# A change to a kernel

A Trainium2 kernel in Tile. Each change is traced through the code before it is run; then its result is given, and at the end why.

## The inputs

From the reference program:

~~~python
D_MODEL = 1024
BATCH = 1
SEQ = 256
DEPTH = 1
CONV_DIM = 512
CONV_WIDTH = 3
NSA_HEADS = 8
NSA_KV_GROUPS = 2
NSA_HPG = NSA_HEADS // NSA_KV_GROUPS
NSA_HEAD_DIM = 64
NSA_DIM = NSA_HEADS * NSA_HEAD_DIM
CMP_LEN = 32
CMP_STRIDE = 16
CMP_HIDDEN = 256
SLC_LEN = 64
SLC_TOPN = 8
SLC_FORCE_BONUS = 1e6
WINDOW = 512
NSA_QBLOCK = 64
GDN_HEADS = 4
GDN_HEAD_DIM = 128
GDN_DIM = GDN_HEADS * GDN_HEAD_DIM
GDN_CONV = 4
GDN_CHUNK = 64
N_BRANCH = 3
BRANCH_DIM = 512
IN_SPLITS = (3 * CONV_DIM, NSA_DIM, 6 * NSA_KV_GROUPS * NSA_HEAD_DIM, 3 * NSA_HEADS, 3 * GDN_DIM, GDN_DIM, GDN_HEADS, GDN_HEADS)
D_IN = 3 * CONV_DIM + NSA_DIM + 6 * NSA_KV_GROUPS * NSA_HEAD_DIM + 3 * NSA_HEADS + 4 * GDN_DIM + 2 * GDN_HEADS
MOE_GROUPS = 4
EXPERTS_PER_GROUP = 8
N_EXPERTS = MOE_GROUPS * EXPERTS_PER_GROUP
TOPK_IN_GROUP = 2
EXPERT_FF = 512
MOE_BLOCK = 256
RMS_EPS = 1e-6
NEG_INF = -1e30
DEPTH_2 = 4
N_MIXERS = 4
N_A = (DEPTH_2 + 3) // 4
N_B = (DEPTH_2 + 2) // 4
N_D = DEPTH_2 // 4
def setup_inputs(seed=0):
    out = dict(first_inputs(seed))
    for name, value in second_inputs(seed + 1).items():
        if name != "x":
            out[name + "_2"] = value
    return out
def setup_inputs(seed=0):
    import zlib
    import numpy as np
    out = dict(_drawn_inputs(seed))
    spreads = {}
    factors = {'nsa_qk_gain': 5.988,
     'cmp_pe': 8.0,
     'gdn_out_gain': 4.898,
     'b_gate': 8.0,
     'b_router_group': 5.395,
     'b_router_expert': 4.738,
     'ada_b_2': 5.105,
     'mlstm_norm_2': 8.0,
     'swa_sinks_2': 8.0,
     'hgrn_lower_bounds_2': 6.007,
     'hgrn_norm_2': 8.0,
     'diff_norm_2': 8.0}
    for name, (base, spread) in spreads.items():
        noise = np.random.default_rng([zlib.crc32(name.encode()), seed]).standard_normal(out[name].shape)
        drawn = base * np.exp(spread * noise) if base else spread * noise
        out[name] = __import__('jax').numpy.asarray(drawn.astype(out[name].dtype))
    for name, factor in factors.items():
        out[name] = (out[name] * factor).astype(out[name].dtype)
    return out
~~~

## The kernel

This version passes the check below. Parts that the changes do not touch are left out, as marked.

~~~python
import math
from contextlib import ExitStack
import numpy as np
import concourse.bass as bass
import concourse.tile as tile
from concourse import mybir
F32 = mybir.dt.float32
F32R = mybir.dt.float32r
BF16 = mybir.dt.bfloat16
I32 = mybir.dt.int32
AF = mybir.ActivationFunctionType
ALU = mybir.AluOpType
AX = mybir.AxisListType
PSUM = bass.MemoryType.PSUM
D = 1024
FFN = 2816
NFC = FFN // 256
# ... lines 18 to 35 left out
class Cols:
    def __init__(self):
        self.at, self.parts, self.n = {}, [], 0
    def add(self, name, a):
        self.at[name] = (self.n, a.shape[1])
# ... lines 41 to 110 left out
        same = (q // (2 * b)) == (f32 // (2 * b))
# ... lines 112 to 114 left out
        same = (p // (2 * b)) == (f // (2 * b))
# ... lines 116 to 141 left out
def pack(I):
    import ml_dtypes
    I = {k: np.asarray(v) for k, v in I.items()}
    A = {"x": I["x"].reshape(2, 128, D).transpose(1, 0, 2)}
# ... lines 146 to 150 left out
    at = {"cv": cv.at, "rv": rv.at, "cf": cf.at, "cb": cb.at, "cn": cn.at}
# ... lines 152 to 158 left out
    cols = [2840 + np.arange(1536),
# ... lines 160 to 178 left out
    A["cw2"] = np.concatenate([_kc(np.concatenate([w2[k], w2[k]], 1)).reshape(128, 256) for k in range(2)], 1)
    A["wr"] = _kc(np.concatenate([I["w_router_group"][0], I["w_router_expert"][0]], 1)).reshape(128, 288)
    eg, eu, ed = I["w_expert_gate"][0], I["w_expert_up"][0], I["w_expert_down"][0]
    n = 32
    gu = np.stack([eg, eu], 1).reshape(n, 2, 2, 4, 128, 512).transpose(0, 1, 2, 4, 3, 5).reshape(n, 4, 128, 2048)
    dn = ed.reshape(n, 2, 2, 128, D).transpose(0, 1, 3, 2, 4).reshape(n, 2, 128, 2048)
    A["we"] = np.concatenate([gu, dn], 1).reshape(16, 2, 6, 128, 2048).transpose(0, 2, 1, 3, 4).reshape(192, 128, 2048)
    ada = []
    for i in range(4):
        for s in range(2):
            ada.append(_blocks(I["ada_w_2"][i, s], 4, 512))
    A["ada"] = np.concatenate(ada, 0)
    ffn = []
    for i in range(4):
        wi, wo = I["ffn_w_in_2"][i], I["ffn_w_out_2"][i]
        g, u, d = _pieces(wi[:, :FFN], 256), _pieces(wi[:, FFN:], 256), _rows(wo, 2)
        ffn.append(np.stack([g, u, d], 1).reshape(-1, 128, 2048))
# ... lines 196 to 205 stand in the diff
    A["sw"] = _pieces(I["swa_w_in_2"][0][:, np.concatenate([sp, np.arange(1024, 1280)])], 256)
    A["swo"] = _rows(I["swa_w_out_2"][0][sp], 2)
    A["hw"] = _pieces(I["hgrn_w_in_2"][0], 256)
    A["hwo"] = _rows(I["hgrn_w_out_2"][0], 2)
    A["dw"] = _pieces(I["diff_w_in_2"][0], 256)
# ... lines 211 to 227 stand in the diff
            nc.sync.dma_start(out=self.x[:, 0], in_=A["x"][:, 0])
        self.const("cf", F32)
        if "x" in A:
            nc.sync.dma_start(out=self.x[:, 1], in_=A["x"][:, 1])
        self.const("cv", F32)
        self.ident = self.c("cf", "ident")
        self.ones = self.cst.tile([128, 128], F32, name="ones")
        nc.vector.memset(self.ones, 1.0)
        k = self.cst.tile([128, 8], F32, name="kc")
        self.K = {}
        for j, v in enumerate((-0.5, 1e-6, 4e-6, 512e-6, 0.5 * math.log(1.0 / 128))):
            nc.vector.memset(k[:, j:j + 1], v)
            self.K[v] = k[:, j:j + 1]
        self.flip = 0
    def late_consts(self):
        nc = self.nc
        n = self.A["rv"].shape[1]
        self.T["rv"] = self.cst.tile([128, n], F32, name="rv")
        nc.sync.dma_start(out=self.T["rv"], in_=self.A["rv"].to_broadcast([128, n]))
        self.const("cb", BF16)
        self.cond = self.cst.tile([128, 8, 32], F32, name="cond")
        nc.gpsimd.memset(self.cond, 0.0)
        cs = self.cst.tile([128, 8], F32, name="condt")
# ... lines 251 to 257 stand in the diff
        self.T[n] = t
    def pool(self, ctx, name, bufs, **kw):
        return ctx.enter_context(self.tc.tile_pool(name=name, bufs=bufs, reuse_waits="tile", **kw))
    def c(self, t, name):
        o, n = self.at[t][name]
        return self.T[t][:, o:o + n]
    def bank(self, tag="b"):
        return self.ps.tile([128, 512], F32, name="ps" + tag, tag=tag, bufs={"a": 2, "b": 3, "c": 3}[tag])
# ... lines 266 to 268 left out
    def copy(self, out, in_, scale=None):
        nc = self.nc
        self.flip ^= 1
        if self.flip:
            nc.scalar.activation(out, in_, AF.Copy, scale=1.0 if scale is None else scale)
        elif scale is None:
            nc.vector.tensor_copy(out, in_)
        else:
            nc.vector.tensor_scalar(out, in_, scale, None, op0=ALU.mult)
    def rpow(self, out, in_, scale, eps, n):
        nc = self.nc
# ... lines 280 to 285 stand in the diff
            t = self.next_slot()
        self.nc.sync.dma_start(out=t, in_=self.A[name][i])
        return t
    def next_slot(self):
        self.turn ^= 1
        return self.slot("raw" if self.turn or not self.both else "raw2")
    def slot(self, tag):
        return self.ring.tile([128, 2048], F32, name=tag, tag=tag, bufs=4)
    def split_into(self, raw, hi, lo):
# ... lines 295 to 302 stand in the diff
            lo = self.wsp.tile([128, 1024], F32R, name="wlo", tag="wlo")
            self.split_into(raw[:, p * 1024:(p + 1) * 1024], hi, lo)
            w.append((hi, lo))
        return w
    @staticmethod
    def kview(w, k, n, a=0, b=None):
        per = 1024 // n
        o = (k % per) * n
        return [t[:, o + a:o + (n if b is None else b)] for t in w[k // per]]
    def mm3(self, out, l, r, start, stop):
        mm = self.nc.tensor.matmul
        mm(out, l[0], r[0], start=start, stop=False)
        mm(out, l[0], r[1], start=False, stop=False)
        mm(out, l[1], r[0], start=False, stop=stop)
    def sl(self, p, *ix):
        return tuple(t[ix] for t in p)
    def gemm_s(self, w, h):
        ps = self.bank()
        for m in range(2):
            for k in range(8):
                self.mm3(ps[:, m * 256:(m + 1) * 256], self.kview(w, k, 256, m * 128, (m + 1) * 128),
                         [t[:, k, :] for t in h], k == 0, k == 7)
        return ps.rearrange("p (m n) -> p m n", m=2)
    def gemm_m(self, w, h):
        ps = self.bank()
        for i in range(2):
            for k in range(8):
# ... lines 330 to 339 stand in the diff
        loops = [(k, i, f) for k in range(2) for i in range(2) for f in range(2)]
        if last:
            loops.sort(key=lambda a: a[1:])
        for k, i, f in loops:
            self.mm3(acc[i][f], [t[:, i * 128:(i + 1) * 128] for t in ch[k]],
                     self.kview(w, k, D, f * 512, (f + 1) * 512), first and k == 0, last and k == 1)
# ... lines 346 to 349 left out
    def put_halves(self, hl, f, gp=False):
        self.nc.scalar.activation(hl[0], f, AF.Copy)
        (self.nc.gpsimd if gp else self.nc.vector).tensor_tensor(hl[1], f, hl[0].bitcast(F32), ALU.subtract)
    def cols(self, t, z, a, c, hl, tags, keep=None):
        nc = self.nc
        banks = [self.bank(g).rearrange("p (k n) -> p k n", k=4) for g in tags]
        r = slice(t * 128, t * 128 + 128)
        for k in range(8):
            nc.tensor.transpose(banks[k // 4][:, k % 4], z[:, k * 128:(k + 1) * 128], self.ident)
        for q in range(2):
            ks = slice(4 * q, 4 * q + 4)
            f = keep[:, ks, r] if keep is not None else self.small.tile([128, 4, 128], F32, name="hf", tag="hf")
            for k in range(4):
                ps, ak = banks[q][:, k], a[:, 4 * q + k:4 * q + k + 1]
                ck = None if c is None else c[:, 4 * q + k:4 * q + k + 1]
                if k % 2 and c is None:
                    nc.scalar.activation(f[:, k], ps, AF.Copy, scale=ak)
                elif k % 2:
                    nc.scalar.activation(f[:, k], ps, AF.Identity, scale=ak, bias=ck)
                elif c is None:
                    nc.vector.tensor_scalar(f[:, k], ps, ak, None, op0=ALU.mult)
# ... lines 371 to 378 stand in the diff
    def rms_cols(self, x, z, scr, a, hl, tags, keep=None):
        nc = self.nc
        ss = self.small.tile([128, 2], F32, name="ss")
        rs = self.small.tile([128, 2], F32, name="rs")
        for i in range(2):
            s, r = ss[:, i:i + 1], rs[:, i:i + 1]
            nc.scalar.activation(scr, x[:, i], AF.Square, accum_out=s)
            self.rpow(r, s, 1.0 / D, 1e-6, 1)
            nc.vector.tensor_scalar(z[:, i], x[:, i], r, None, op0=ALU.mult)
            self.cols(i, z[:, i], a, None, hl, tags[i], keep)
    def small_proj(self, P, w, n, h, **kw):
        nc = self.nc
        ps = self.bank("c")[:n, :256]
# ... lines 392 to 397 left out
        for i in range(2):
            nc.tensor.transpose(pt[:, i], u[:, i * 128:(i + 1) * 128], self.ident[:n, :n])
        return pt
    def transposed(self, pairs):
        for out, in_ in pairs:
            self.nc.tensor.transpose(out, in_, self.ident)
    def mixer1(self):
        nc, A, c = self.nc, self.A, self.c
# ... lines 406 to 423 stand in the diff
                wk = lambda k: wc[:, k * 12 + ch:k * 12 + ch + 1]
                u, y, th = ps[:, m], P.tile([128, 256], F32, name="cy", tag="w1k", bufs=4), P.tile([128, 256], F32, name="cth", tag="w1k", bufs=4)
                nc.scalar.activation(y, u, AF.Copy, scale=wk(3))
                for s in (1, 2, 3):
                    nc.vector.scalar_tensor_tensor(y[:, s:], u[:, :256 - s], wk(3 - s), y[:, s:], op0=ALU.mult, op1=ALU.add)
                last = nc.scalar.activation(th, y, AF.Tanh, scale=0.5)
# ... lines 430 to 433 left out
        self.put_halves(swh, sw)
        ps = self.small_proj(P, swh, 32, h, tag="w1k", bufs=4)
# ... lines 436 to 442 left out
        rb = lambda n, k: c("rv", n).unsqueeze(1).to_broadcast([128, 2, k])
# ... lines 444 to 455 left out
        ps = self.gemm_s(self.weights("w1", 8), h)
        self.head_norm64(P, ps, kT, [c("cv", "qk_gain")[:, j:j + 1] for j in (2, 3)])
        vr = P.tile([128, 2, 256], F32, name="vr")
        ps = self.gemm_m(self.weights("w1", 9), h)
        self.copy(vr, ps)
        B = []
        for kvi in range(2):
            ps = self.gemm_s(self.weights("w1", 10 + kvi), h)
            Bt = P.tile([128, 16, 2, 16], F32, name=f"cB{kvi}", tag="p4", bufs=2)
# ... lines 465 to 533 left out
        acc = self.out_proj("wout", 0, 4, lambda k: [t[:, k] for t in mh])
        for i in range(2):
            for f in range(2):
                sl = slice(f * 512, (f + 1) * 512)
# ... lines 538 to 542 left out
        nc.scalar.activation(out, out, AF.Exp, scale=-1.0)
# ... lines 544 to 559 left out
    def rsqrt_cols(self, out, ps, scale, eps, after=None):
        nc = self.nc
        with self.tc.issue_after(self.ln_table(after).ins) if after is not None else ExitStack():
            nc.scalar.activation(out, ps, AF.Ln, scale=scale, bias=self.K[eps])
        nc.scalar.activation(out, out, AF.Exp, scale=-0.5)
    def head_norm64(self, P, ps, out, gain):
        nc = self.nc
        sq = P.tile([128, 2, 256], F32, name="hsq", tag="w2p", bufs=2)
# ... lines 568 to 570 left out
        rs = P.tile([128, 2, 256], F32, name="hrs", tag="w2p", bufs=2)
# ... lines 572 to 574 left out
    def compress(self, P, P2, B):
# ... lines 576 to 601 left out
        ps = self.bank("c")[:, :32]
# ... lines 603 to 606 left out
        sq = P.tile([128, 32], F32, name="ksq", tag="w1k", bufs=4)
        nc.vector.tensor_tensor(sq, kr, kr, ALU.mult)
        ps = self.bank("c")[:, :32]
        nc.tensor.matmul(ps, self.ones, sq, start=True, stop=True)
# ... lines 611 to 618 left out
        ps = self.bank("c")[:, :128]
# ... lines 620 to 627 left out
    def delta_rule(self, P, P2, G, beta, g, last):
# ... lines 629 to 634 left out
        for j in range(4):
            sq = P.tile([128, 512], F32, name="hsq", tag="w2g", bufs=2)
# ... lines 637 to 640 left out
            rs = P.tile([128, 512], F32, name="hrs", tag="w2g", bufs=2)
# ... lines 642 to 645 left out
        ps = self.bank("a")[:, :8]
# ... lines 647 to 663 left out
        nc.scalar.activation(E, E, AF.Exp, scale=-1.0)
# ... lines 665 to 667 left out
        be = P.tile([128, 4], F32, name="be")
# ... lines 669 to 673 left out
        at = big[2]
# ... lines 675 to 678 left out
        for i in range(2):
            sl = slice(i * 128, (i + 1) * 128)
# ... lines 681 to 694 left out
        for i in range(2):
            sl = slice(i * 128, (i + 1) * 128)
# ... lines 697 to 704 left out
        ps = self.bank("a").rearrange("p (h n) -> p h n", h=4)
# ... lines 706 to 709 left out
        ps = self.bank("a").rearrange("p (h n) -> p h n", h=4)
# ... lines 711 to 714 left out
        ps = self.bank("a").rearrange("p (h n) -> p h n", h=4)
# ... lines 716 to 719 left out
        ps = self.bank("a").rearrange("p (h n) -> p h n", h=4)
# ... lines 721 to 723 left out
        ps = self.bank("a").rearrange("p (h n) -> p h n", h=4)
# ... lines 725 to 739 left out
    def delta_out(self, P, o, h):
        nc, c = self.nc, self.c
        for j in range(2):
            pz = self.gemm_s(self.weights("w1", 12 + j), h)
            oj = o[:, 2 * j:2 * j + 2]
            sq = P.tile([128, 2, 256], F32, name="hsq", tag="w2g", bufs=2)
# ... lines 746 to 748 left out
            rs = P.tile([128, 2, 256], F32, name="hrs", tag="w2g", bufs=2)
# ... lines 750 to 768 left out
        mm = nc.tensor.matmul
# ... lines 770 to 813 left out
    def nsa(self, P, P2, qT, kT, vr, kc, vblk, ng):
        nc, c = self.nc, self.c
        y = qT
        mm = nc.tensor.matmul
        for i in range(2):
# ... lines 819 to 844 left out
            for br in range(2):
                for gi in range(2):
# ... lines 847 to 860 left out
                    for hh in range(4):
                        nc.scalar.activation(p4[:, hh, :nk * 128], p4[:, hh, :nk * 128], AF.Exp, bias=mx[:, hh:hh + 1],
                                             scale=2.0 ** -(4 * gi + hh + 1), accum_out=sm[:, hh:hh + 1])
# ... lines 864 to 878 left out
    def route(self, P, h, wr):
# ... lines 880 to 888 left out
        ps = self.bank()[:, :72].rearrange("p (i n) -> p i n", i=2)
        for i in range(2):
            nc.tensor.matmul(ps[:, i], lt[:, i * 128:(i + 1) * 128], c("cf", "eye64")[:, :36], start=True, stop=True)
        T = lambda name, *s: P.tile([128, *s], F32, name=name)
        V = nc.vector
        bc = lambda a, *s: a.to_broadcast([128, *s])
        bre = bc(c("rv", "b_re").unsqueeze(1), 2, 32)
        lg, le = T("lg", 2, 4), T("le", 2, 32)
# ... lines 897 to 943 left out
        gate, asg = T("gate", 2, 32), T("asg", 2, 32)
# ... lines 945 to 951 left out
        mm = nc.tensor.matmul
        ps = self.bank()[:, :96].rearrange("p (i n) -> p i n", i=3)
# ... lines 954 to 969 left out
        return rank, gate, ni
    def experts(self, P2, hrow, rank, gate):
        nc, c = self.nc, self.c
        mm = nc.tensor.matmul
# ... lines 974 to 980 stand in the diff
                for e in range(2):
# ... lines 982 to 984 left out
                    nc.vector.tensor_scalar(pg[:, i, s], io, r, gate[:, i, 2 * q + e:2 * q + e + 1], op0=ALU.is_equal, op1=ALU.mult)
# ... lines 986 to 988 left out
            nc.scalar.activation(ct, ps, AF.Copy)
# ... lines 990 to 1014 left out
            yd = P2.tile([128, D], F32, name="yd")
            py = [self.bank(), self.bank()]
            for d in range(2):
                for k in range(2):
                    for f in range(2):
                        for e in range(2):
                            w = W[8 + 2 * d + e].rearrange("p (k n) -> p k n", n=D)
# ... lines 1022 to 1025 left out
            for i in range(2):
                for f in range(2):
                    mm(acc[i][f], ct[:, i * 128:(i + 1) * 128], yd[:, f * 512:(f + 1) * 512], start=q == 0, stop=q == 15)
        for i in range(2):
            for f in range(2):
                sl = self.x[:, i, f * 512:(f + 1) * 512]
                nc.vector.tensor_tensor(sl, acc[i][f], sl, ALU.add)
# ... lines 1033 to 1039 stand in the diff
        nc.gpsimd.dma_start(out=wr.rearrange("p k n -> p (k n)"), in_=A["wr"])
        gn = P.tile([128, D], F32, name="gn")
        nc.gpsimd.dma_start(out=gn, in_=A["rb"][24:25].to_broadcast([128, D]))
        h = self.act.tile([128, 2, D], F32, name="hrow", tag="xl")
        hT = self.act.tile([128, 8, 256], F32, name="hT", tag="xh")
        self.rms_cols(self.x, h, P2.tile([128, D], F32, name="sqs", tag="yd"), c("cv", "norm_ffn"), None, ("cc", "bb"), hT)
        for i in range(2):
            nc.gpsimd.tensor_tensor(h[:, i], h[:, i], gn, ALU.mult)
        rank, gate, ni = self.route(P, hT, wr)
# ... lines 1049 to 1078 stand in the diff
            for k in range(4):
                mm(pc[:, k:k + 1], t[:, k * 128:(k + 1) * 128], self.ones[:, 0:1], start=True, stop=True)
            o = sc[:, 4 * n:4 * n + 4]
            nc.vector.scalar_tensor_tensor(o, pc, 0.0 if n < 2 else 1.0, c("cv", f"adab{i}{s}")[:, 4 * n:4 * n + 4],
                                           op0=ALU.add, op1=ALU.add)
        def row():
            g = self.ada[i, s][2][:, (n - 4) * 512:(n - 3) * 512]
            pb = self.bank(tag)
            mm(pb, self.ones, t, start=True, stop=True)
            nc.vector.scalar_tensor_tensor(g, pb, 1.0, g, op0=ALU.add, op1=ALU.add)
        return columns if n < 4 else row
    def modulation(self, i, s, lo=0, hi=6, tag="b", second=False):
        late = None
        for n in range(lo, hi):
            f = self.mod_slice(i, s, n, tag, second)
            if late is not None:
                late()
            late = f
        late()
    def norm_add(self, i, s, acc, nxt, tags=("bb", "bc")):
# ... lines 1099 to 1130 stand in the diff
                late = nl
                if t == 0:
                    a1, sh = self.ada[nxt][:2]
                    ac = P.tile([128, 2, 8], F32, name="lnac")
                    nc.vector.tensor_tensor(ac[:, 0], g, a1, ALU.mult)
# ... lines 1136 to 1145 stand in the diff
                    e = nc.gpsimd if nxt is not None or t == 0 else nc.vector
                    e.tensor_tensor(self.x[:, t, sl], r[:, t, sl], lg[:, sl], ALU.mult)
                    e.tensor_tensor(self.x[:, t, sl], self.x[:, t, sl], lb[:, sl], ALU.add)
                    if nxt is not None:
                        nc.scalar.activation(self.x[:, t, sl], self.x[:, t, sl], AF.Copy, scale=ALPHA)
                    elif "out" in A:
                        nc.sync.dma_start(out=A["out"][:, t, sl], in_=self.x[:, t, sl])
        ctx.close()
        return h
    def first_input(self):
        a1, sh = self.ada[0, 0][:2]
# ... lines 1157 to 1160 left out
    def alpha(self):
        for t in range(2):
            self.nc.scalar.activation(self.x[:, t], self.x[:, t], AF.Copy, scale=ALPHA)
    def ffn(self, i, h):
        nc = self.nc
        acc = self.accs()
        pend = None
        with ExitStack() as ctx:
            P = self.pool(ctx, "ffn", 3)
# ... lines 1170 to 1176 stand in the diff
                    a = P.tile([128, 2, 256], F32, name="fa")
                    nc.scalar.activation(a, pg, AF.Silu)
                    pu = self.gemm_s(self.weights("ffn", b + 1), h)
                    if late is not None:
                        late()
                    nc.vector.tensor_tensor(a, pu, a, ALU.mult)
                    fh = [P.tile([128, 2, 256], F32R, name="fah"), P.tile([128, 2, 256], F32R, name="fal")]
# ... lines 1184 to 1194 stand in the diff
            h = self.norm_add(i, 0, acc, (i, 1), ("cc", "bb"))
            acc = self.ffn(i, h)
            h = self.norm_add(i, 1, acc, (i + 1, 0) if i < 3 else None)
    def mlstm(self, h):
        nc, tc, c = self.nc, self.tc, self.c
        mm = nc.tensor.matmul
# ... lines 1201 to 1212 stand in the diff
        nf = P.tile([128, 2, 4], F32, name="nf")
        nc.vector.tensor_scalar(nf, gt[:, :, 4:8], -1.0, None, op0=ALU.mult)
# ... lines 1215 to 1226 left out
        for i in range(2):
            nc.tensor.transpose(pI[:, i * 128:(i + 1) * 128], gt[:, i, 0:4], self.ident)
        Bt = P.tile([4, 256], F32, name="Bt")
        nc.vector.tensor_copy(Bt, pB)
        a = P.tile([4, 256], F32, name="at")
        nc.vector.tensor_tensor(a, pI, Bt, ALU.subtract)
        M = P.tile([4, 256], F32, name="M0", tag="Mt", bufs=2)
        nc.vector.tensor_scalar(M, a, 0.0, None, op0=ALU.max)
        s = 1
        while s < 256:
            M2 = P.tile([4, 256], F32, name="M1", tag="Mt", bufs=2)
            nc.vector.tensor_copy(M2[:, :s], M[:, :s])
            nc.vector.tensor_tensor(M2[:, s:], M[:, s:], M[:, :256 - s], ALU.max)
            M, s = M2, 2 * s
        nc.vector.tensor_tensor(Bt, Bt, M, ALU.add)
        pa = self.bank("a")[:, :8].rearrange("p (i n) -> p i n", i=2)
        for i in range(2):
            nc.tensor.transpose(pa[:, i], a[:, i * 128:(i + 1) * 128], self.ident[:4, :4])
# ... lines 1245 to 1247 left out
        Mb = P.tile([128, 4, 256], F32, name="Mb")
# ... lines 1249 to 1259 stand in the diff
            self.copy(qk[:, 2 * j:2 * j + 2], self.gemm_s(self.weights("mw", j), h))
# ... lines 1261 to 1263 left out
        le = c("cb", "le").unsqueeze(1).to_broadcast([128, 2, 128])
        def project(hh):
            v = P.tile([128, 2, 256], F32, name="mv", bufs=2)
            self.copy(v, self.gemm_m(self.weights("mw", 4 + hh), h))
            ps = self.gemm_s(self.weights("mw", 8 + hh), h)
            o2 = P.tile([128, 2, 256], F32, name="mo", bufs=2)
            nc.scalar.activation(o2, ps, AF.Tanh, scale=0.5)
# ... lines 1271 to 1274 left out
        def head(hh, v, o2):
            q, k = qk[:, hh], qk[:, 4 + hh]
            W = P2.tile([128, 384], F32, name="W")
            nc.vector.tensor_scalar(W[:, :256], Mb[:, hh], ar[:, 0, hh:hh + 1], 0.0, op0=ALU.subtract, op1=ALU.max)
            nc.vector.tensor_scalar(W[:, 256:], Mb[:, hh, 128:], ar[:, 1, hh:hh + 1], 0.0, op0=ALU.subtract, op1=ALU.max)
# ... lines 1280 to 1288 left out
            for out, l in ((pd, None), (pn[:, 0], 0), (pn[:, 1], 1)):
                lv = lambda i: self.ones if l is None else v[:, i, l * 128:(l + 1) * 128]
                mm(out, lv(0), W[:, :256], start=True, stop=False)
                mm(out[:, 128:], lv(1), W[:, 256:], start=False, stop=True)
# ... lines 1293 to 1297 left out
            nc.vector.tensor_tensor(hv, pn, d.unsqueeze(1).to_broadcast([128, 2, 256]), ALU.mult)
            sq = P2.tile([128, 2, 256], F32, name="msq")
            nc.scalar.activation(sq, hv, AF.Square)
            ps = self.bank("c")[:, :256]
            for m in range(2):
                mm(ps, self.ones, sq[:, m], start=m == 0, stop=m == 1)
            self.rsqrt_cols(d, ps, 1.0 / 256, 1e-6)
            nc.vector.tensor_tensor(hv, hv, d.unsqueeze(1).to_broadcast([128, 2, 256]), ALU.mult)
            nc.vector.tensor_tensor(hv, hv, o2, ALU.mult)
            self.put_halves([t[:, 2 * hh:2 * hh + 2] for t in y], hv)
        vo = project(0)
        for hh in range(4):
            head(hh, *vo)
# ... lines 1311 to 1317 stand in the diff
        nc, c = self.nc, self.c
        V = nc.vector
        P = self.cst
# ... lines 1321 to 1325 left out
        V.tensor_tensor(an, pf.unsqueeze(2).to_broadcast([128, 2, 8]), c("cf", "inv").unsqueeze(1).to_broadcast([128, 2, 8]), ALU.mult)
        k = P.tile([128, 2, 8], F32, name="rk_")
        MAGIC = 1.5 * 2.0 ** 23
        V.tensor_scalar(k, an, float(np.float32(1.0 / (2 * math.pi))), MAGIC, op0=ALU.mult, op1=ALU.add)
        V.tensor_scalar(k, k, MAGIC, None, op0=ALU.subtract)
# ... lines 1331 to 1347 left out
        V = self.nc.vector
# ... lines 1349 to 1360 left out
    def swa(self, h):
        nc, c = self.nc, self.c
        mm = nc.tensor.matmul
        V = nc.vector
        ctx = ExitStack()
        P = self.pool(ctx, "sw", 1)
        P2 = self.pool(ctx, "swb", 2)
# ... lines 1368 to 1385 left out
        def softmax(j, i, qT):
            W = (i + 1) * 128
# ... lines 1388 to 1418 left out
        def finish(j, yps):
            t = P2.tile([128, 2, 256], F32, name="yt")
            V.tensor_copy(t.rearrange("p a (i n) -> p a i n", i=2), yps.rearrange("p i a n -> p a i n"))
            self.put_halves([u[:, 2 * j:2 * j + 2] for u in y], t, gp=True)
# ... lines 1423 to 1428 left out
        late, nq = None, prepare(0)
        for j in range(4):
# ... lines 1431 to 1434 left out
            if late is not None:
                attend(j - 1, late)
            ps.append(softmax(j, 1, qT))
# ... lines 1438 to 1444 stand in the diff
        nc, c = self.nc, self.c
        mm = nc.tensor.matmul
        V = nc.vector
        ctx = ExitStack()
        P = self.pool(ctx, "df", 1)
        P2 = self.pool(ctx, "dfb", 2)
# ... lines 1451 to 1461 left out
        gn = P.tile([128, 1], F32, name="dgn")
        V.tensor_scalar(gn, c("cv", "dnorm"), 1.0 - LAM_INIT, None, op0=ALU.mult)
# ... lines 1464 to 1478 left out
        def softmax(i, qT, kT):
            W = (i + 1) * 128
# ... lines 1481 to 1483 left out
            for g in range(2):
# ... lines 1485 to 1488 left out
                for a in range(2):
                    k = 2 * a + g
                    V.tensor_tensor_reduce(p4[:, k, :W], ps[:, a, :W], mask, 1.0, 2 * NEG, ALU.add, ALU.max, mx[:, k:k + 1])
            V.tensor_scalar(mx, mx, -1.0, None, op0=ALU.mult)
            for k in range(4):
                nc.scalar.activation(p4[:, k, :W], p4[:, k, :W], AF.Exp, bias=mx[:, k:k + 1], accum_out=sm[:, k:k + 1])
            V.reciprocal(sm, sm)
            V.tensor_tensor(sm[:, 1::2], sm[:, 1::2], nl.to_broadcast([128, 2]), ALU.mult)
            for a in range(2):
                p0, p1 = p4[:, 2 * a, :W], p4[:, 2 * a + 1, :W]
# ... lines 1499 to 1501 left out
        def attend(j, ps, v):
            yps = self.bank("a").rearrange("p (a n) -> p a n", a=2)
            for i in range(2):
# ... lines 1505 to 1507 left out
                self.copy(pts[:, :, :i + 1], pt[:, :, :i + 1])
# ... lines 1509 to 1522 stand in the diff
            qT, kT, v = nx
# ... lines 1524 to 1526 left out
            if late is not None:
                attend(j - 1, *late)
            ps.append(softmax(1, qT, kT))
# ... lines 1530 to 1536 stand in the diff
        nc, tc, c = self.nc, self.tc, self.c
        mm = nc.tensor.matmul
        V = nc.vector
        ctx = ExitStack()
        P = self.pool(ctx, "hg", 1)
        P2 = self.pool(ctx, "hgb", 2)
        lb4 = P.tile([128, 4, 8], F32, name="lb4")
        hl = c("cv", "hlb").rearrange("p (j n) -> p j n", j=4)
        m = P.tile([128, 8], F32, name="lbm")
        V.tensor_tensor(m, hl[:, 0], hl[:, 1], ALU.max)
        for j in (2, 3):
            V.tensor_tensor(m, m, hl[:, j], ALU.max)
        V.tensor_tensor(lb4, hl, m.unsqueeze(1).to_broadcast([128, 4, 8]), ALU.subtract)
        nc.scalar.activation(lb4, lb4, AF.Exp)
        lb = P.tile([128, 8], F32, name="lb")
        V.tensor_tensor(lb, lb4[:, 1], lb4[:, 2], ALU.add)
        V.tensor_tensor(m, lb4[:, 0], lb4[:, 3], ALU.add)
        V.tensor_tensor(m, m, lb, ALU.add)
        V.reciprocal(m, m)
        V.tensor_tensor(lb, lb, m, ALU.mult)
        c1, nc1, c0 = (P.tile([128, 8], F32, name=n) for n in ("lc1", "lnc1", "lc0"))
# ... lines 1558 to 1564 stand in the diff
            for j in (2 * k, 2 * k + 1):
                ps = self.gemm_s(self.weights("hw", 4 + j), h)
                for m in range(2):
                    hh = 2 * j + m
                    th = P2.tile([128, 256], F32, name="hth")
                    nc.scalar.activation(th, ps[:, m], AF.Tanh, scale=0.5)
                    V.tensor_scalar(Fl[k][:, hh % 4], th, c1[:, hh:hh + 1], c0[:, hh:hh + 1], op0=ALU.mult, op1=ALU.add)
                    V.tensor_scalar(Kx[k][:, hh % 4], th, nc1[:, hh:hh + 1], c1[:, hh:hh + 1], op0=ALU.mult, op1=ALU.add)
            for j in (2 * k, 2 * k + 1):
                self.copy(Q[k][:, 2 * (j % 2):2 * (j % 2) + 2], self.gemm_s(self.weights("hw", j), h))
        def scores(k):
            q, kk, f = Q[k], Kx[k], Fl[k]
# ... lines 1577 to 1636 left out
        ins = []
# ... lines 1638 to 1648 left out
        for j in range(4):
            v, sg = ins[j]
# ... lines 1651 to 1659 left out
            nc.scalar.activation(o, ps, AF.Copy)
            sq = P2.tile([128, 2, 256], F32, name="hsq")
            nc.scalar.activation(sq, ps, AF.Square)
            ps = self.bank("c").rearrange("p (h n) -> p h n", h=2)
            mm(ps, self.ones, sq, start=True, stop=True)
            self.rsqrt_cols(sq, ps, 1.0 / 128, 1e-6)
            V.tensor_tensor(o, o, sq, ALU.mult)
            for m in range(2):
                hh = 2 * j + m
# ... lines 1669 to 1675 stand in the diff
    import concourse.bacc as bacc
    from concourse.bass_utils import run_bass_kernel_spmd
    arrays, at = pack(inputs)
    arrays = {f"in_{k}": v for k, v in arrays.items()}
    nc = bacc.Bacc("TRN2", target_bir_lowering=False, num_devices=1)
    A = {}
    for k, a in arrays.items():
        A[k[3:]] = nc.dram_tensor(k, a.shape, mybir.dt.from_np(a.dtype), kind="ExternalInput").ap()
    out = nc.dram_tensor("out_0", (128, 2, D), F32, kind="ExternalOutput").ap()
    with tile.TileContext(nc) as tc, ExitStack() as ctx:
        k = Kernel(ctx, tc, A, at)
# ... lines 1687 to 1689 left out
        k.second()
    r = run_bass_kernel_spmd(nc, [arrays], core_ids=[0])
    y = np.asarray(r.results[0]["out_0"])
    return np.ascontiguousarray(y.transpose(1, 0, 2)).reshape(1, 256, D)
~~~

## The check

Each version is built for the chip and then run in the instruction-level simulator with its race detector on. The run must end, and the outputs must be finite and agree with the reference within bounds. A version can fail by a data race, a semaphore race, a deadlock, NaN or inf, wrong values, a read of memory that it has not written, or a refusal by the build. The simulator fills memory that was never written with NaN and refuses most reads of bytes that still belong to an earlier tile. Tile gives a tile its slot at its first write; tiles of one tag take their slots in the order in which the code first writes them, while other ready work may be reordered; a deadlock over slots is found when the kernel is built.

## Change 1, to the kernel above

~~~diff
--- before.py
+++ after.py
@@ -196,10 +196,6 @@
     A["ffn"] = np.concatenate(ffn, 0)
     m = I["mlstm_w_in_2"][0]
     A["mw"] = _pieces(m[:, :3072], 256)
-    sel = np.zeros((4, 4, 128), np.float32)
-    for h in range(4):
-        sel[h, h] = 1
-    A["sel"] = sel.reshape(4, 512)
     A["mws"] = _kc(m[:, 3072:]).reshape(128, 64)
     A["mwo"] = _rows(I["mlstm_w_out_2"][0], 2)
     sp = np.concatenate([h * 64 + np.arange(64) for c in range(8) for h in (c, 8 + c)])
@@ -211,17 +207,16 @@
     A["dwo"] = _rows(I["diff_w_out_2"][0], 2)
     return {k: np.ascontiguousarray(v) for k, v in A.items()}, at
 class Kernel:
-    def __init__(self, ctx, tc, A, at, ring=8):
-        self.tc, self.nc, self.A, self.at, self.ring_n = tc, tc.nc, A, at, ring
+    def __init__(self, ctx, tc, A, at):
+        self.tc, self.nc, self.A, self.at, self.ctx = tc, tc.nc, A, at, ctx
         nc = self.nc
         self.cst = self.pool(ctx, "cst", 1)
-        self.wsp = self.pool(ctx, "wsp", 3)
         self.act = self.pool(ctx, "act", 1)
         self.small = self.pool(ctx, "small", 2)
         self.ps = self.pool(ctx, "ps", 4, space=PSUM)
         self.ring = self.pool(ctx, "ring", 4)
-        self.mod = self.pool(ctx, "mod", 2)
         self.both, self.turn = True, 0
+        self.ada, self.early = {}, {}
         self.x = self.cst.tile([128, 2, D], F32, name="xrow")
         self.T = {}
         if "x" in A:
@@ -251,7 +246,9 @@
         nc.scalar.activation(cs, self.c("cv", "c"), AF.Tanh, scale=0.5)
         nc.vector.tensor_scalar(cs, cs, 0.5, 0.5, op0=ALU.mult, op1=ALU.add)
         nc.vector.tensor_tensor(self.cond[:, :, 0], cs, self.c("cv", "c"), ALU.mult)
-        self.ada = {}
+        self.mws = self.cst.tile([128, 64], F32, name="mws")
+        if "mws" in self.A:
+            nc.sync.dma_start(out=self.mws, in_=self.A["mws"])
     def const(self, n, dt, pool=None):
         t = (pool or self.cst).tile([128, self.A[n].shape[1]], dt, name=n)
         self.nc.sync.dma_start(out=t, in_=self.A[n])
@@ -280,6 +277,8 @@
         nc.vector.tensor_scalar(out, in_, scale, eps, op0=ALU.mult, op1=ALU.add)
         return nc.gpsimd.tensor_tensor(out, out, self.K[-0.5].to_broadcast([128, n]), ALU.pow)
     def load(self, name, i, second=False):
+        if (name, i) in self.early:
+            return self.early.pop((name, i))
         if second:
             t = self.ring2.tile([128, 2048], F32, name="raw", tag="raw")
         else:
@@ -295,8 +294,11 @@
         nc = self.nc
         nc.scalar.activation(hi, raw, AF.Copy)
         nc.vector.tensor_tensor(lo, raw, hi.bitcast(F32), ALU.subtract)
-    def weights(self, name, i, raw=None):
-        raw = raw or self.load(name, i)
+    def weights(self, name, i, gate=None):
+        raw = self.load(name, i)
+        if gate is not None:
+            r = raw.rearrange("p (k n) -> p k n", k=2)
+            self.nc.gpsimd.tensor_tensor(r, r, gate.unsqueeze(1).to_broadcast([128, 2, D]), ALU.mult)
         w = []
         for p in range(2):
             hi = self.wsp.tile([128, 1024], F32R, name="whi", tag="whi")
@@ -330,10 +332,10 @@
                 self.mm3(ps[:, i * 256:(i + 1) * 256], [t[:, k, i * 128:(i + 1) * 128] for t in h],
                          self.kview(w, k, 256), k == 0, k == 7)
         return ps.rearrange("p (m n) -> p m n", m=2)
-    def out_proj(self, name, i0, n, chunks):
+    def out_proj(self, name, i0, n, chunks, gate=None):
         acc = self.accs("bbba")
         for j in range(n):
-            w = self.weights(name, i0 + j)
+            w = self.weights(name, i0 + j, gate)
             self.down(acc, w, [chunks(2 * j), chunks(2 * j + 1)], j == 0, j == n - 1)
         return acc
     def down(self, acc, w, ch, first, last):
@@ -371,8 +373,9 @@
                 else:
                     nc.vector.tensor_scalar(f[:, k], ps, ak, ck, op0=ALU.mult, op1=ALU.add)
             if hl is not None:
-                nc.scalar.activation(hl[0][:, ks, r], f, AF.Copy)
+                last = nc.scalar.activation(hl[0][:, ks, r], f, AF.Copy)
                 nc.vector.tensor_tensor(hl[1][:, ks, r], f, hl[0][:, ks, r].bitcast(F32), ALU.subtract)
+        return last if hl is not None else None
     def to_cols(self, z, a, c, hl, tags=("bb", "bc"), keep=None):
         for t in range(2):
             self.cols(t, z[:, t], a, c, hl, tags[t], keep)
@@ -406,18 +409,20 @@
         x = self.x
         ctx = ExitStack()
         P = self.pool(ctx, "p1", 1)
+        self.wsp = self.pool(ctx, "p1w", 4)
         PL = self.pool(ctx, "p1l", 1)
         P2 = self.pool(ctx, "p1b", 2)
         self.both = False
         h = self.halves([128, 8, 256], "x")
         self.rms_cols(x, x, P.tile([128, D], F32, name="scr", tag="p4", bufs=2), c("cv", "norm_mix"), h, ("bb", "bc"))
-        raw = [self.load("w1", j) for j in range(3)]
+        for j in range(3):
+            self.early["w1", j] = self.load("w1", j)
         sw = P.tile([128, 256], F32, name="w1s", tag="i1", bufs=5)
         nc.sync.dma_start(out=sw, in_=A["w1s"])
         self.late_consts()
         G = PL.tile([128, 12, 256], F32, name="G", tag="G")
         for j in range(6):
-            ps = self.gemm_s(self.weights("w1", j, raw[j] if j < 3 else None), h)
+            ps = self.gemm_s(self.weights("w1", j), h)
             for m in range(2):
                 ch = 2 * j + m
                 wc = c("cv", "gconv")
@@ -974,7 +979,7 @@
         io = c("cf", "iota64")
         acc = self.accs()
         for q in range(16):
-            W = [self.load("we", 12 * q + k, k % 4 == 3) for k in range(12)]
+            W = [self.load("we", 12 * q + k, k % 7 in (2, 4, 6)) for k in range(12)]
             pm = P2.tile([128, 2, 128], F32, name="pm")
             pg = P2.tile([128, 2, 128], F32, name="pgm")
             for i in range(2):
@@ -1033,7 +1038,8 @@
     def moe(self):
         nc, tc, A, c = self.nc, self.tc, self.A, self.c
         ctx = ExitStack()
-        self.ring2 = self.pool(ctx, "ring2", 3)
+        self.mod = self.pool(self.ctx, "mod", 2)
+        self.ring2 = self.pool(ctx, "ring2", 6)
         P = self.pool(ctx, "moe", 1)
         P2 = self.pool(ctx, "moeb", 2)
         wr = P.tile([128, 8, 36], F32, name="wr")
@@ -1049,30 +1055,37 @@
         self.modulation(0, 0, second=True)
         self.rope_tables()
         self.experts(P2, h, rank, gate)
+        for j in range(0):
+            self.early["mw", j] = self.load("mw", j)
         rv = nc.values_load(ni[0:1, 0:1], min_val=0, max_val=3)
         with tc.If(rv > 0):
             with tc.For_i(0, rv, 1):
                 nc.vector.tensor_scalar(rank, rank, -64.0, None, op0=ALU.add)
                 self.experts(P2, h, rank, gate)
         ctx.close()
-    def mod_slice(self, i, s, n, tag="b", second=False):
+    def mod_slice(self, i, s, n, tag="b", second=False, pe=True):
         nc, c, A = self.nc, self.c, self.A
         mm = nc.tensor.matmul
         if (i, s) not in self.ada:
             sc = self.mod.tile([128, 16], F32, name="adac", bufs=3)
             self.ada[i, s] = [sc[:, 8:16], sc[:, 0:8], None, sc]
         sc = self.ada[i, s][3]
-        W = [self.load("ada", (2 * i + s) * 12 + 2 * n + d, second and (2 * n + d) % 4 == 3).rearrange("p (k n) -> p k n", n=512)
+        W = [self.load("ada", (2 * i + s) * 12 + 2 * n + d, second and (2 * n + d) % 7 in (2, 4, 6)).rearrange("p (k n) -> p k n", n=512)
              for d in range(2)]
-        ps = self.bank(tag)
-        for d in range(2):
-            for k in range(4):
-                mm(ps[32 * k:32 * k + 32], self.cond[:, 4 * d + k], W[d][:, k], start=d == 0, stop=d == 1)
         t = self.mod.tile([128, 512], F32, name="adap")
-        nc.scalar.activation(t, ps, AF.Copy)
+        if pe:
+            ps = self.bank(tag)
+            for d in range(2):
+                for k in range(4):
+                    mm(ps[32 * k:32 * k + 32], self.cond[:, 4 * d + k], W[d][:, k], start=d == 0, stop=d == 1)
+            nc.scalar.activation(t, ps, AF.Copy)
+        else:
+            nc.vector.tensor_scalar(t, W[0][:, 0], self.cond[:, 0, 0:1], None, op0=ALU.mult)
+            for k in range(1, 8):
+                nc.vector.scalar_tensor_tensor(t, W[k // 4][:, k % 4], self.cond[:, k, 0:1], t, op0=ALU.mult, op1=ALU.add)
         if n == 4:
             gb = self.mod.tile([128, D], F32, name="adag")
-            nc.gpsimd.dma_start(out=gb, in_=A["rb"][16 + 2 * i + s:17 + 2 * i + s].to_broadcast([128, D]))
+            nc.sync.dma_start(out=gb, in_=A["rb"][16 + 2 * i + s:17 + 2 * i + s].to_broadcast([128, D]))
             self.ada[i, s][2] = gb
         def columns():
             pc = self.bank(tag)[:, :4]
@@ -1099,32 +1112,29 @@
         nc, c, A = self.nc, self.c, self.A
         ctx = ExitStack()
         P = self.pool(ctx, "ln", 1)
-        gate = self.ada[i, s][2]
         st = P.tile([128, 2, 2, 6], F32, name="lnst")
         mv = P.tile([128, 2, 2], F32, name="lnmv")
         rs = P.tile([128, 2], F32, name="lnrs")
         nm = P.tile([128, 2], F32, name="lnnm")
         r, lgb = (self.next_slot().rearrange("p (t n) -> p t n", t=2) for _ in range(2))
         lg, lb = lgb[:, 0], lgb[:, 1]
-        nc.gpsimd.dma_start(out=lg, in_=A["rb"][2 * i + s:2 * i + s + 1].to_broadcast([128, D]))
-        nc.gpsimd.dma_start(out=lb, in_=A["rb"][8 + 2 * i + s:9 + 2 * i + s].to_broadcast([128, D]))
+        nc.sync.dma_start(out=lg, in_=A["rb"][2 * i + s:2 * i + s + 1].to_broadcast([128, D]))
+        nc.sync.dma_start(out=lb, in_=A["rb"][8 + 2 * i + s:9 + 2 * i + s].to_broadcast([128, D]))
         g, b = c("cv", f"lng{i}{s}"), c("cv", f"lnb{i}{s}")
         h, late = None, None
         if nxt is not None:
             late = self.mod_slice(*nxt, 3, "a")
         for t in range(2):
-            eng = nc.gpsimd if t == 0 else nc.vector
             for f in range(2):
                 sl = slice(f * 512, (f + 1) * 512)
-                nc.vector.tensor_tensor(r[:, t, sl], acc[t][f], gate[:, sl], ALU.mult)
-                eng.tensor_tensor(r[:, t, sl], self.x[:, t, sl], r[:, t, sl], ALU.add)
+                nc.vector.tensor_tensor(r[:, t, sl], acc[t][f], self.x[:, t, sl], ALU.add)
                 nc.vector.bn_stats(st[:, t, f], r[:, t, sl])
             nc.vector.bn_aggr(mv[:, t], st[:, t])
             last = self.rpow(rs[:, t:t + 1], mv[:, t, 1:2], 1.0, 1e-5, 1)
             nc.vector.scalar_tensor_tensor(nm[:, t:t + 1], mv[:, t, 0:1], -1.0, rs[:, t:t + 1], op0=ALU.mult, op1=ALU.mult)
             for f in range(2):
                 z = r[:, t, f * 512:(f + 1) * 512]
-                nc.scalar.activation(z, z, AF.Identity, scale=rs[:, t:t + 1], bias=nm[:, t:t + 1])
+                la = nc.scalar.activation(z, z, AF.Identity, scale=rs[:, t:t + 1], bias=nm[:, t:t + 1])
             if nxt is not None:
                 nl = self.mod_slice(*nxt, 4 + t, "a")
                 late()
@@ -1136,10 +1146,10 @@
                     nc.vector.tensor_tensor(ac[:, 1], b, a1, ALU.mult)
                     nc.vector.tensor_tensor(ac[:, 1], ac[:, 1], sh, ALU.add)
                     h = self.halves([128, 8, 256], "x")
-                self.cols(t, r[:, t], ac[:, 0], ac[:, 1], h, tags[t])
+                la = self.cols(t, r[:, t], ac[:, 0], ac[:, 1], h, tags[t])
         if late is not None:
             late()
-        with self.tc.issue_after(last.ins):
+        with self.tc.issue_after(last.ins), self.tc.issue_after(la.ins):
             for t in range(2):
                 for f in range(2):
                     sl = slice(f * 512, (f + 1) * 512)
@@ -1170,7 +1180,7 @@
             for j in range(NFC + 1):
                 late = None
                 if NFC - 3 <= j < NFC and i < 3:
-                    late = self.mod_slice(i + 1, 0, j - NFC + 3)
+                    late = self.mod_slice(i + 1, 0, j - NFC + 3, pe=False)
                 if j < NFC:
                     b = (i * NFC + j) * 3
                     pg = self.gemm_s(self.weights("ffn", b), h)
@@ -1184,11 +1194,12 @@
                     self.put_halves(fh, a)
                 if pend is not None:
                     jj, p = pend
-                    w = self.weights("ffn", (i * NFC + jj) * 3 + 2)
+                    w = self.weights("ffn", (i * NFC + jj) * 3 + 2, self.ada[i, 1][2])
                     self.down(acc, w, [[t[:, k] for t in p] for k in range(2)], jj == 0, jj == NFC - 1)
                 pend = (j, fh)
         return acc
     def second(self):
+        self.wsp = self.pool(self.ctx, "wsp", 4)
         h = self.first_input()
         for i in range(4):
             acc = (self.mlstm, self.swa, self.hgrn2, self.diff)[i](h)
@@ -1201,12 +1212,9 @@
         ctx = ExitStack()
         P = self.pool(ctx, "ml", 1)
         P2 = self.pool(ctx, "mlb", 2)
-        sel = P.tile([4, 4, 128], F32, name="sel")
-        nc.gpsimd.dma_start(out=sel.rearrange("p h n -> p (h n)"), in_=self.A["sel"])
-        w = P.tile([128, 64], F32, name="spw")
-        nc.gpsimd.dma_start(out=w, in_=self.A["mws"])
+        sel = lambda k: self.ident[:4, k:k + 1].to_broadcast([4, 128])
         wh = [P.tile([128, 64], F32R, name="spwh"), P.tile([128, 64], F32R, name="spwl")]
-        self.put_halves(wh, w)
+        self.put_halves(wh, self.mws)
         ps = self.small_proj(P, wh, 8, h)
         gt = P.tile([128, 2, 8], F32, name="gt")
         nc.vector.tensor_tensor(gt, ps, c("rv", "m_bg").unsqueeze(1).to_broadcast([128, 2, 8]), ALU.add)
@@ -1249,11 +1257,11 @@
         for q in range(2):
             ps = self.bank("a").rearrange("p (h n) -> p h n", h=2)
             for k in range(2):
-                mm(ps[:, k], sel[:, 2 * q + k], Bt, start=True, stop=True)
+                mm(ps[:, k], sel(2 * q + k), Bt, start=True, stop=True)
             nc.scalar.activation(em[:, 2 * q:2 * q + 2], ps, AF.Exp, scale=-1.0)
             ps = self.bank("a").rearrange("p (h n) -> p h n", h=2)
             for k in range(2):
-                mm(ps[:, k], sel[:, 2 * q + k], M, start=True, stop=True)
+                mm(ps[:, k], sel(2 * q + k), M, start=True, stop=True)
             nc.vector.tensor_copy(Mb[:, 2 * q:2 * q + 2], ps)
         qk = P.tile([128, 8, 256], F32, name="qk")
         for j in range(4):
@@ -1311,7 +1319,7 @@
             if hh < 3:
                 vo = project(hh + 1)
         self.modulation(0, 1, 0, 3)
-        acc = self.out_proj("mwo", 0, 4, lambda k: [t[:, k] for t in y])
+        acc = self.out_proj("mwo", 0, 4, lambda k: [t[:, k] for t in y], self.ada[0, 0][2])
         ctx.close()
         return acc
     def rope_tables(self):
@@ -1438,7 +1446,7 @@
             late = ps
         self.modulation(1, 1, 0, 3)
         attend(3, late)
-        acc = self.out_proj("swo", 0, 4, lambda k: [t[:, k] for t in y])
+        acc = self.out_proj("swo", 0, 4, lambda k: [t[:, k] for t in y], self.ada[1, 0][2])
         ctx.close()
         return acc
     def diff(self, h):
@@ -1509,14 +1517,14 @@
                 for a in range(2):
                     for t in range(i + 1):
                         mm(yps[:, a, i * 128:(i + 1) * 128], v[:, t, a * 128:(a + 1) * 128], pts[:, a, t], start=t == 0, stop=t == i)
-            t, sq, rs = (P2.tile([128, 512], F32, name=n) for n in ("yt", "ysq", "yrs"))
+            t, sq = (P2.tile([128, 512], F32, name=n) for n in ("yt", "ysq"))
             yf = yps.rearrange("p a n -> p (a n)")
             V.tensor_copy(t, yf)
             nc.scalar.activation(sq, yf, AF.Square)
             ps = self.bank("a")
             mm(ps, self.ones, sq, start=True, stop=True)
-            self.rsqrt_cols(rs, ps, 1.0 / 128, 1e-6)
-            V.scalar_tensor_tensor(t, t, gn, rs, op0=ALU.mult, op1=ALU.mult)
+            self.rsqrt_cols(sq, ps, 1.0 / 128, 1e-6)
+            V.scalar_tensor_tensor(t, t, gn, sq, op0=ALU.mult, op1=ALU.mult)
             self.put_halves([u[:, 2 * j:2 * j + 2] for u in y], t.rearrange("p (a n) -> p a n", a=2))
         late, nx = None, prepare(0)
         for j in range(4):
@@ -1530,7 +1538,7 @@
             late = (ps, v)
         self.modulation(3, 1, 0, 3)
         attend(3, *late)
-        acc = self.out_proj("dwo", 0, 4, lambda k: [t[:, k] for t in y])
+        acc = self.out_proj("dwo", 0, 4, lambda k: [t[:, k] for t in y], self.ada[3, 0][2])
         ctx.close()
         return acc
     def hgrn2(self, h):
@@ -1558,7 +1566,8 @@
         V.tensor_scalar(c1, lb, -0.5, 0.5, op0=ALU.mult, op1=ALU.add)
         V.tensor_scalar(nc1, c1, -1.0, None, op0=ALU.mult)
         V.tensor_tensor(c0, lb, c1, ALU.add)
-        Q = [P.tile([128, 4, 256], F32, name=f"hq{k}") for k in range(2)]
+        Q = self.next_slot().rearrange("p (k h n) -> p k h n", k=2, h=4)
+        Q = [Q[:, k] for k in range(2)]
         Kx = [P.tile([128, 4, 256], F32, name=f"hk{k}") for k in range(2)]
         Fl = [P.tile([128, 4, 256], F32, name=f"hf{k}") for k in range(2)]
         def project(k):
@@ -1669,7 +1678,7 @@
                 V.scalar_tensor_tensor(o[:, m], o[:, m], c("cv", "hnorm")[:, hh:hh + 1], sg[:, m], op0=ALU.mult, op1=ALU.mult)
             self.put_halves([t[:, 2 * j:2 * j + 2] for t in y], o)
         self.modulation(2, 1, 0, 3)
-        acc = self.out_proj("hwo", 0, 4, lambda k: [t[:, k] for t in y])
+        acc = self.out_proj("hwo", 0, 4, lambda k: [t[:, k] for t in y], self.ada[2, 0][2])
         ctx.close()
         return acc
 def kernel(**inputs):
~~~

### Trace

1. Hunks in order.
- pack: drops array `sel`.
- `__init__`: drops pools `wsp` (3) and `mod` (2); stores `ctx`; creates `ada`, `early`.
- `late_consts`: new `cst` tile `mws` [128,64], sync DMA.
- `load`: returns a tile parked in `early`.
- `weights`, `out_proj`: optional `gate`, GpSimd multiply in place on `raw`.
- `cols`: returns the last ScalarE copy.
- `mixer1`: `wsp` becomes local pool `p1w` (4); three `w1` loads go to `early`.
- `experts`: ring2 choice `k % 7 in (2, 4, 6)`.
- `moe`: `mod` opened on `self.ctx`; `ring2` 3 to 6 bufs; empty `range(0)` loop.
- `mod_slice`: same ring2 rule; `pe=False` VectorE path; `gb` DMA on sync.
- `norm_add`: gate multiply removed; `lg`, `lb` on sync; second `issue_after`.
- `ffn`: `pe=False`; gate on down weights.
- `second`: new `wsp` (4).
- `mlstm`: `sel` from `ident`; `self.mws`; gate. `swa`: gate.
- `diff`: `rs` merged into `sq`; gate.
- `hgrn2`: `Q` in a ring slot; gate.

2. Gate arithmetic. `down` reads `kview(w, k, D, f*512, (f+1)*512)`: `per` = 1, so half k of `raw` holds row block k with 1024 output columns. `r` is [128,2,1024] and `gate` is [128,1024], equal on all partitions, so column n is scaled by gate[n], the old product. `ada[i,s][2]` is set at n == 4 and finished by `row()` for n = 4, 5: in `moe` for (0,0), in `norm_add` through `mod_slice(*nxt, 4 + t)` and the final `late()` for the rest, all before the consuming `out_proj` or `ffn`. `adag` has 2 slots: (0,1) is written in `norm_add(0,0)`, and (1,0) takes the slot of (0,0), released after `mlstm`. Both GpSimd operands are SBUF fp32. The `wout` call passes no gate. The values agree up to rounding.

3. `pe=False`. `cond[:, k, 0]` holds silu(c), the other 31 columns are zero. `t[p,n]` = sum over k of W_k[p,n]·cond[p,k]; `columns()` contracts over partitions with `ones[:, 0:1]`, giving the same dot product as the PE path, whose `t` is nonzero on rows 0, 32, 64, 96. With NFC = 11, j = 8, 9, 10 give n = 0, 1, 2, all `columns`. The first `tensor_scalar` writes all of `t` before the seven updates.

4. `sel(k)`: `ident[:4, k:k+1]` broadcast to [4,128] has row k all ones, equal to `sel[:, k]` with `sel[h, h] = 1`. It starts at partition 0 like `Bt` and `M`. Whether a zero step is allowed on an fp32 stationary operand, the Trainium skill does not say; this stays an open risk. `mws` is DMA-written in `late_consts`, before `put_halves(wh, self.mws)`. In `diff`, `sq` is read by the matmul into `ps`, then overwritten by `rsqrt_cols` reading `ps`, a data chain that orders the two.

5. Does `experts` run out of ring slots? k = 2, 4, 6, 9, 11 go to ring2: 5 of 6 slots. The other 7 alternate `raw`/`raw2`, 4+3 of 4+4 when `both` is true (the line restoring it is left out). Down weights 8..11 are live together: 8 and 10 in ring, 9 and 11 in ring2. A whole q fits, so no load waits on a reader in its own trip. In `modulation(second=True)` at most two loads per slice are live.

6. Pool nesting. `mod` is entered on `self.ctx` before `ring2`, `moe`, `moeb`, which close first; `p1w` closes with `mixer1`; `wsp` reopens in `second` before any `weights` call there. `moe` as printed uses `load` only. `ring2` grows by 3 × 8 KiB = 24 KiB while `wsp` (2 × 3 × 4 KiB = 24 KiB) is absent. In `second`, `wsp` grows 8 KiB; `diff` frees 4 KiB, `hgrn2` 8 KiB, `mlstm` about 2 KiB. In `mixer1`, `mod` (about 12 KiB) pays for the 8 KiB. The totals cannot be formed from the printed lines.

7. Does `Q` block its tag? `Q` takes one slot at its first write, `self.copy(Q[0]...)` in `project(0)`, after the loads hw 4, 5 and 0, whose DMAs are written earlier. It stays until `scores(1)`. Three slots of the tag remain, and each `weights` tile is released after its two splits. A slot comes from the free pool, so later loads cycle through three. All of `Q` is written: k = 0, 1 and j%2 = 0, 1 cover [2,4,256] = 2048 columns. The call order of `project` and `scores` is left out.

8. Does `norm_add` run out of slots? `r` and `lgb` take opposite tags, call them A and B. `mod_slice(*nxt, 3)` loads one A and one B before `r` is first written; slices 4 and 5 add one each. A: W3, `r`, W4, W5 = 4; B: `lgb`, W3, W4, W5 = 4. It fits even with no release.

9. The new `issue_after(la.ins)`. For `nxt` not None, `la` is the t = 1, q = 1 ScalarE copy in `cols`; `h` is not None, so `last` is bound. The ALPHA copies on ScalarE queue behind it; that copy depends on transposes of `r`, not on the block. For `nxt` None, `la` is the last Identity and the block has no ScalarE work. No cycle forms. The block overwrites `x` after the VectorE add reads it, tracked as write-after-read. `r = acc + x` has one PSUM input. The VectorE read of `acc` is one instruction per bank as before, so the release of those banks is unchanged.

10. Sync-queue cycles. `lg`, `lb`, `gb` now share the queue with weight loads. `lgb` waits for a ring slot released by the readers of already-issued loads; `gb` waits for the `adag` slot of step 2, whose last reader is a GpSimd multiply in an earlier `out_proj` or `ffn`, depending only on earlier loads. All are fp32 to fp32 with no cast, and `late_consts` issues the same kind of broadcast on sync for `rv`; the Trainium skill, "DMA: Bandwidth & Descriptors", allows a repeated source. In `mixer1`, `early` pops the same three tiles the old `raw` list held.

11. Weighing. No fault follows from the printed lines. Open risks, by order of meeting: SBUF space in `second` and the zero-step `sel` operand (build refusal), then a slot deadlock around `Q`. The riskiest new access is the in-place GpSimd multiply on `raw` between its DMA and `split_into`; it is closed by `raw = self.load(name, i)` followed by write and reads on one tracked tile, and by the final `late()` in `norm_add` completing the gate first. The version should pass.

Verdict before the run: it passes the check (chance of passing: 70 in 100).

### Result

The version passed the check.

## Why change 1 passed

A near version deadlocked:

~~~text
DeadlockException: Deadlock detected!
Tile adag_11736 (needed by I-11737, InstDMACopy from kernel.py::1088) is waiting for a slot of tag 'adag' (without tag= or offset=, a tile's tag is its name) of pool 'mod' (bufs=2); all of that tag's slots are held by adag_4217, adag_9753.
Tile raw2_6380 (needed by I-6362, BassTileConditionalBlock from kernel.py::1061) is waiting for a slot of tag 'raw2' (without tag= or offset=, a tile's tag is its name) of pool 'ring' (bufs=4); only 2 of that tag's slots are held (by raw2_6340, raw2_6344), but this control-flow block can't start until as many are free as its body uses.
[cut]
~~~

From that version to this one:

~~~diff
--- before.py
+++ after.py
@@ -1056,5 +1056,5 @@
         self.rope_tables()
         self.experts(P2, h, rank, gate)
-        for j in range(4):
+        for j in range(0):
             self.early["mw", j] = self.load("mw", j)
         rv = nc.values_load(ni[0:1, 0:1], min_val=0, max_val=3)
~~~

The tightest place is the `ring` pool at `with tc.If(rv > 0):` in `moe`. The near version's message states it for this block and the tag `raw2`: the block can't start until as many of that tag's slots are free as its body uses.

The body calls `experts`, where `k % 7 in (2, 4, 6)` sends 5 of 12 loads per trip to `ring2` and 7 to `next_slot`. Over 16 trips that is 112 loads, 56 on `raw2` when the tags alternate, cycling through `bufs=4`; the message shows that the two slots left free are fewer than the body uses.

With `range(4)`, four `mw` loads are parked in `early` before the block, two per tag. These are likely `raw2_6340` and `raw2_6344`, the two held slots in the message. Their readers are `self.weights("mw", j)` in `mlstm`, after the block, so the block waits for slots that only later code releases. The `adag` wait is likely a consequence: the reader of the oldest gate tile lies in `mlstm`, also behind the block.

`for j in range(0):` keeps this version right: nothing is parked, and every earlier ring tile has its readers before the `If`. The three `w1` tiles parked in `mixer1` are popped by the loop that follows them, with no control-flow block printed in between. The run was in the simulator; a run on the chip is not run.

The trace in hindsight. The trace missed the deciding place: step 1 only noted the "empty `range(0)` loop", and step 5 counted slots within one trip (5 on `ring2`, 7 on `ring`) without testing slots held at entry to `tc.If`. Steps 2, 3, 8 and 10 closed the value and slot risks that they name.

Steps 5 and 8 rested on the left-out line that restores `both`; step 7 on the left-out call order of `project` and `scores`; step 6 could not form space totals. The pass settles SBUF space, the slot question around `Q`, and that the build accepts the zero-step `sel(k)` operand; its behaviour on the chip is not run.

To carry over. When a change adds or parks loads ahead of a `tc.If` or `tc.For_i` block, list the tiles of each tag still held at entry whose readers come after the block, and compare the free slots with what the body uses of that tag.
